# A change to a kernel

A Trainium2 kernel in Tile. Each change is traced through the code before it is run; then its result is given, and at the end why.

## The inputs

From the reference program:

~~~python
D_MODEL = 1024
BATCH = 1
SEQ = 1024
DEPTH = 1
DEC_BATCH = 1
DEC_SEQ = 64
PAST_LEN = 1024
CHUNK = 64
N_PREV_CHUNKS = 8
BAND_PAST = N_PREV_CHUNKS * CHUNK
BAND = BAND_PAST + CHUNK
HEAD_DIM = 64
H_A = 8
H_B = 8
WIDTH_A = H_A * HEAD_DIM
WIDTH_B = H_B * HEAD_DIM
MIX_WIDTH = WIDTH_A + WIDTH_B
IN_COLS = 3 * WIDTH_A + 3 * WIDTH_B + H_B
REL_CLIP = 128
Q_BLOCK = 128
N_MEM = 256
H_M = 4
HEAD_DIM_M = D_MODEL // H_M
D_FF = 2816
CONV_W = 3
EPS = 1e-6
kernel_name = "hybrid_chunk_band_fox_stream_step"
_drawn_inputs = setup_inputs
def setup_inputs(seed: int = 0) -> dict:
    key = jax.random.key(seed)
    ks = jax.random.split(key, 32)
    f32 = jnp.float32
    L = DEPTH
    la = min(BAND_PAST, PAST_LEN)
    def nrm(k, shape, scale=1.0):
        return jax.random.normal(k, shape, f32) * scale
    def gain(k, shape):
        return 1.0 + 0.1 * nrm(k, shape)
    return {
        'x_prompt': nrm(ks[0], (BATCH, SEQ, D_MODEL)),
        'x_sample': nrm(ks[1], (DEC_BATCH, DEC_SEQ, D_MODEL)),
        'cache_a_k': nrm(ks[2], (L, DEC_BATCH, la, H_A, HEAD_DIM)),
        'cache_a_v': nrm(ks[3], (L, DEC_BATCH, la, H_A, HEAD_DIM)),
        'cache_b_k': nrm(ks[4], (L, DEC_BATCH, PAST_LEN, H_B, HEAD_DIM)),
        'cache_b_v': nrm(ks[5], (L, DEC_BATCH, PAST_LEN, H_B, HEAD_DIM)),
        'cache_b_logf': jax.nn.log_sigmoid(3.0 + nrm(ks[6], (L, DEC_BATCH, PAST_LEN, H_B))),
        'cache_mem_k': nrm(ks[7], (L, DEC_BATCH, N_MEM, H_M, HEAD_DIM_M)),
        'cache_mem_v': nrm(ks[8], (L, DEC_BATCH, N_MEM, H_M, HEAD_DIM_M)),
        'state_conv': nrm(ks[9], (L, DEC_BATCH, CONV_W - 1, D_FF)),
        'mem_prompt': nrm(ks[10], (BATCH, N_MEM, D_MODEL)),
        'w_in': nrm(ks[11], (L, D_MODEL, IN_COLS), D_MODEL ** -0.5),
        'b_f': 3.0 + 0.1 * nrm(ks[12], (L, H_B)),
        'g_qa': gain(ks[13], (L, HEAD_DIM)),
        'g_ka': gain(ks[14], (L, HEAD_DIM)),
        'rel_bias': nrm(ks[15], (L, H_A, 2 * REL_CLIP + 1), 0.1),
        'g_qb': gain(ks[16], (L, HEAD_DIM)),
        'g_kb': gain(ks[17], (L, HEAD_DIM)),
        'w_o': nrm(ks[18], (L, MIX_WIDTH, D_MODEL), MIX_WIDTH ** -0.5),
        'g_norm1': gain(ks[19], (L, D_MODEL)),
        'g_norm2': gain(ks[20], (L, D_MODEL)),
        'g_mem': gain(ks[21], (L, D_MODEL)),
        'w_mq': nrm(ks[22], (L, D_MODEL, D_MODEL), D_MODEL ** -0.5),
        'w_mkv': nrm(ks[23], (L, D_MODEL, 2 * D_MODEL), D_MODEL ** -0.5),
        'g_mq': gain(ks[24], (L, HEAD_DIM_M)),
        'g_mk': gain(ks[25], (L, HEAD_DIM_M)),
        'w_mo': nrm(ks[26], (L, D_MODEL, D_MODEL), D_MODEL ** -0.5),
        'g_norm3': gain(ks[27], (L, D_MODEL)),
        'w_up': nrm(ks[28], (L, D_MODEL, 2 * D_FF), D_MODEL ** -0.5),
        'w_conv': nrm(ks[29], (L, CONV_W, D_FF), CONV_W ** -0.5),
        'b_conv': nrm(ks[30], (L, D_FF), 0.02),
        'w_down': nrm(ks[31], (L, D_FF, D_MODEL), D_FF ** -0.5),
    }
def setup_inputs(seed=0):
    import zlib
    import numpy as np
    out = dict(_drawn_inputs(seed))
    spreads = {}
    factors = {'cache_b_logf': 2.864,
     'g_qa': 7.228,
     'rel_bias': 8.0,
     'g_norm2': 4.99,
     'g_mq': 4.36,
     'b_conv': 5.477}
    for name, (base, spread) in spreads.items():
        noise = np.random.default_rng([zlib.crc32(name.encode()), seed]).standard_normal(out[name].shape)
        drawn = base * np.exp(spread * noise) if base else spread * noise
        out[name] = __import__('jax').numpy.asarray(drawn.astype(out[name].dtype))
    for name, factor in factors.items():
        out[name] = (out[name] * factor).astype(out[name].dtype)
    return out
~~~

## The kernel

This version passes the check below. Parts that the changes do not touch are left out, as marked.

~~~python
from contextlib import ExitStack
import concourse.bass as bass
import concourse.tile as tile
from concourse import mybir
from concourse._compat import with_exitstack
F32 = mybir.dt.float32
F32R = mybir.dt.float32r
ACT = mybir.ActivationFunctionType
ALU = mybir.AluOpType
AX = mybir.AxisListType
PSUM = bass.MemoryType.PSUM
DRAM = bass.MemoryType.DRAM
P = 128
T = 1024
S = 64
N = T + S
D = 1024
KT = 8
NT = T // P
NF = 22
# ... lines 21 to 29 stand in the diff
BIG = 3e38
SPLIT = ((0, 0), (0, 1), (1, 0))
CHUNKS = ((0, 384), (384, 384), (768, 320))
H, Q = N // 2, N // 4
ROWS = (0, 4, 1, 5, 2, 6, 3, 7)
NG = NF // 2
@with_exitstack
def hybrid_step(ctx: ExitStack, tc: tile.TileContext, i: dict, o: dict):
    nc = tc.nc
    act, dve, pool, pe = nc.scalar, nc.vector, nc.gpsimd, nc.tensor
    def f32(ap):
        return ap.bitcast(F32)
    act.preload_act_table_set("natural_log_exp_and_others")
    const = ctx.enter_context(tc.tile_pool(name="const", bufs=1, side="left"))
    dram = ctx.enter_context(tc.tile_pool(name="dram", bufs=1, space=DRAM))
    ident = const.tile([P, P], F32, name="ident")
    pool.memset(ident, 0.0)
    pool.affine_select(out=ident, in_=ident, compare_op=ALU.not_equal, fill=1.0, base=0,
                       pattern=[[-1, P]], channel_multiplier=1)
    gcol = const.tile([P, 4, KT], F32, name="gcol")
    mhalf = const.tile([P, 4], F32, name="mhalf")
    dve.memset(mhalf, -0.5)
# ... lines 52 to 58 stand in the diff
    negc = dram.tile([8, T], F32, name="negc")
    negs = dram.tile([8, N], F32, name="negs")
    def rsq(pl, ms, out, n, rows=P):
        y = pl.tile([rows, n], F32, name="rsq_y", bufs=3)
        a = pl.tile([rows, n], F32, name="rsq_a", bufs=3)
        act.activation(y, ms, ACT.Ln)
        act.activation(y, y, ACT.Exp, scale=-0.5)
        dve.tensor_tensor(a, ms, y, op=ALU.mult)
        dve.scalar_tensor_tensor(a, a, -0.5, y, op0=ALU.mult, op1=ALU.mult)
        dve.scalar_tensor_tensor(out, a, 1.5, y, op0=ALU.add, op1=ALU.mult)
    small = ctx.enter_context(tc.tile_pool(name="small", bufs=1, side="left"))
# ... lines 70 to 75 left out
    msum, rmem, emem = (small.tile([P, 2], F32, name=x) for x in ("msum", "rmem", "emem"))
# ... lines 77 to 80 left out
    ps = banks.enter_context(tc.tile_pool(name="ps", bufs=1, space=PSUM))
    wk = right.enter_context(tc.tile_pool(name="wk", bufs=1, side="right"))
    heads = ExitStack()
    wa = heads.enter_context(tc.tile_pool(name="wa", bufs=1, side="right"))
    def bank(tag):
        return ps.tile([P, 512], F32, name=tag, bufs=1 if tag in ("tq", "O") else 2)
    left = ExitStack()
    xp = left.enter_context(tc.tile_pool(name="xp", bufs=1, side="left"))
    wp = left.enter_context(tc.tile_pool(name="wp", bufs=1, side="left"))
    x2 = [xp.tile([P, KT, T], F32R, name=f"x{n}") for n in ("hi", "lo")]
    xs = xp.tile([P, KT, 2, S], F32R, name="xs")
    def load_w(p, k):
        nw = 392 if p == 0 else 384
        raw = wp.tile([P, 392], F32, name="wraw", bufs=4)
        nc.sync.dma_start(raw[:, :nw], i["w0"][k] if p == 0 else i["w1"][p - 1, k])
        return raw
    def split_w(p, k, raw):
        nw = 392 if p == 0 else 384
        hi = wp.tile([P, 392], F32R, name="whi", bufs=12)
        lo = wp.tile([P, 392], F32R, name="wlo", bufs=12)
        act.copy(hi[:, :nw], raw[:, :nw])
        e = dve if k % 2 and (p == 0 or k > 3) else pool
        e.tensor_tensor(lo[:, :nw], raw[:, :nw], f32(hi[:, :nw]), op=ALU.subtract)
        return hi, lo
    def split_x(hi, lo, raw, k):
        if k % 2:
            pool.tensor_scalar(hi, raw, gcol[:, 0, k:k + 1], 1.0, op0=ALU.mult, op1=ALU.mult)
        else:
            act.activation(hi, raw, ACT.Copy, scale=gcol[:, 0, k:k + 1])
        dve.scalar_tensor_tensor(lo, raw, gcol[:, 0, k:k + 1], f32(hi), op0=ALU.mult, op1=ALU.subtract)
    def mem_stats():
        for t in range(2):
            xn = wk.tile([P, N], F32, name="s", bufs=4)
            nc.sync.dma_start(xn[:, :D], i["mem"][t * P:(t + 1) * P])
            act.activation(xn[:, :D], xn[:, :D], ACT.Square, scale=1.0 / 32, accum_out=msum[:, t:t + 1])
        dve.tensor_scalar(msum, msum, EPS, None, op0=ALU.add)
        rsq(wk, msum, rmem, 2)
        dve.tensor_scalar(emem, msum, EPS, None, op0=ALU.mult)
# ... lines 119 to 123 left out
    def stats(t):
# ... lines 125 to 128 left out
        act.activation(xn[:rows, :D], xn[:rows, :D], ACT.Square, scale=1.0 / 32, accum_out=ssq[:rows, t:t + 1])
    def stats_end(t0, t1):
        ms = wk.tile([P, 9], F32, name="ms1", bufs=2)
        n = t1 - t0
        dve.tensor_scalar(ms[:, :n], ssq[:, t0:t1], EPS, None, op0=ALU.add)
        rsq(wk, ms[:, :n], rstd1[:, t0:t1], n)
        dve.tensor_scalar(eps1[:, t0:t1], ms[:, :n], EPS, None, op0=ALU.mult)
    def load_x(c, z):
# ... lines 137 to 141 left out
        nc.sync.dma_start(raw, i["xT"][4 * z:4 * z + 4, :, c * 256:c * 256 + n].rearrange("k p t -> p k t"))
# ... lines 143 to 146 left out
    def columns(c, z, raw=None):
        raw = raw or load_x(c, z)
# ... lines 149 to 156 left out
    def load_x0(a, b):
        nc.sync.dma_start(xraws[a // 4][:, a % 4:a % 4 + b - a], i["xT"][a:b, :, 0:256].rearrange("k p t -> p k t"))
    load_x0(0, 2)
    nc.sync.dma_start(gcol, i["gcol"].rearrange("n p k -> p n k"))
# ... lines 161 to 164 left out
    for k in (4, 6):
        raw = wa.tile([P, T], F32, name="bias", bufs=2)[:, :784].rearrange("p (k c) -> p k c", k=2)
# ... lines 167 to 172 left out
    for k in range(KT):
# ... lines 174 to 185 left out
    class Group:
        def __init__(self):
            self.kh = wa.tile([P, 2, 256], F32R, name="kh", bufs=5)
            self.kl = wa.tile([P, 2, 256], F32R, name="kl", bufs=5)
            self.v = wa.tile([P, 2, 2, 2, 64], F32R, name="v", bufs=5)
            self.q = wa.tile([P, 2, 256], F32R, name="q", bufs=2)
    groups = {}
    def squares(src, rows):
        sq = wk.tile([P, 256], F32, name="sq", bufs=2)
        act.activation(sq[:rows], src, ACT.Square, scale=0.125)
        return sq
    def qk_norm(p, sq, raw, eps_ap, rows):
        kind = p // 4
        m = wa.tile([P, 4], F32, name="m", bufs=3)
        r = wa.tile([P, 4], F32, name="r", bufs=3)
# ... lines 201 to 212 left out
    def gained(hi, lo, src, g, rows=slice(0, P)):
        act.activation(hi, src, ACT.Copy, scale=g)
        dve.scalar_tensor_tensor(lo, src[rows], g[rows], f32(hi[rows]), op0=ALU.mult, op1=ALU.subtract)
# ... lines 216 to 243 left out
        raw = wa.tile([P, 256], F32, name="qkraw", bufs=2)
# ... lines 245 to 273 left out
    def proj_sample(p, subs):
# ... lines 275 to 279 left out
        sm = wa.tile([S, 392], F32, name="sm", bufs=1)
# ... lines 281 to 300 left out
    def forget():
# ... lines 302 to 308 left out
        def logs():
# ... lines 310 to 316 left out
            dve.tensor_tensor(z, z, c, op=ALU.subtract)
            dve.scalar_tensor_tensor(lf.rearrange("p t h -> p (t h)"), fl, 0.0, z, op0=ALU.min, op1=ALU.subtract)
            nc.sync.dma_start(o["logf"][0:T].rearrange("(t p) h -> p t h", p=P), lf[:, 0:NT])
            nc.sync.dma_start(o["logf"][T:N], lf[:S, NT])
        def turned(c0):
            nonlocal lt
            if c0 == 0:
                lt = wk.tile([P, N], F32, name="s", bufs=4)
            tp = bank("tq").rearrange("p (a b) -> p a b", a=4)
            n = min(4, 9 - c0)
            for t in range(c0, c0 + n):
                pe.transpose(tp[:8, t - c0], lf[:, t], ident)
            if n == 4:
                dve.tensor_copy(lt[:8, c0 * P:c0 * P + 512], tp[:8].rearrange("p t n -> p (t n)"))
            else:
                dve.tensor_copy(ls, tp[:8, 0, :S])
        def scan(n):
            nonlocal lt, cs
            cs = wk.tile([P, N], F32, name="s", bufs=4)
            if n == N:
                lt = wk.tile([P, N], F32, name="s", bufs=4)
                nc.sync.dma_start(lt[:8, 0:T], i["clogf"])
                dve.tensor_copy(lt[:8, T:N], ls)
            dve.tensor_tensor_scan(cs[:8, :n], lt[:8, :n], lt[:8, :n], 0.0, op0=ALU.add, op1=ALU.bypass)
            dve.tensor_scalar(lt[:8, :n], cs[:8, :n], -1.0, None, op0=ALU.mult)
            nc.sync.dma_start(negc if n == T else negs, lt[:8, :n])
        def back(n):
            tp = bank("tq").rearrange("p (a b) -> p a b", a=4)
            tf = tp.rearrange("p a b -> p (a b)")
            if n == T:
# ... lines 347 to 349 left out
            else:
                pe.transpose(tf[:S, 0:8], cs[:8, T:N], ident[:8, :8])
                ev = tf[:S, 0:8].rearrange("p (q two) -> p q two", two=2)
                dve.tensor_copy(stok[0:S], ev[:, :, 0])
                act.copy(stok[S:P], ev[:, :, 1])
        return [[logs]] + [[lambda a=a: turned(a)] for a in (0, 4, 8)] + [[lambda: scan(T)], [lambda: back(T), lambda: scan(N)], [lambda: back(N)]]
# ... lines 356 to 358 left out
    def load_bias(p):
        for h in range(2):
            if p < 4:
                t = wa.tile([P, T], F32, name="bias", bufs=2)[:, :640]
# ... lines 363 to 367 left out
            else:
                t = wa.tile([P, T], F32, name="bias", bufs=2)
                head = 2 * (p - 4) + h
                nc.sync.dma_start(t, negc[head:head + 1].broadcast_to([P, T]))
            bias[p, h] = t
    mixes = {}
    class Attn:
# ... lines 375 to 383 left out
        def score(self, j):
# ... lines 385 to 389 left out
            if p >= 4:
                head = 2 * (p - 4) + h
                pool.tensor_scalar(s[:, :n], bias[p, h][:, :n], ctok[:, t, head:head + 1], 1.0, op0=ALU.add, op1=ALU.mult)
# ... lines 393 to 400 left out
            for kg in range(w0 // 2, t // 2 + 1):
# ... lines 402 to 404 left out
                for m, kk in enumerate((groups[p, kg].kh, groups[p, kg].kl)):
                    pe.matmul(sp[:, a:a + (k1 - k0) * P], q, kk[:, h, src], start=m == 0, stop=m == 1)
            mx = wk.tile([P, 1], F32, name="mx", bufs=4)
            sm = wk.tile([P, 1], F32, name="ssum", bufs=4)
            dve.tensor_tensor_reduce(out=s[:, :n], in0=sp[:, off:off + n], in1=b, scale=-1.0, scalar=BIG,
                                     op0=ALU.add, op1=ALU.min, accum_out=mx)
            act.activation(s[:, :n], s[:, :n], ACT.Exp, bias=mx, scale=-1.0, accum_out=sm)
            dve.reciprocal(sm, sm)
            if j or p < 4:
                pool.tensor_scalar(s[:, :n], s[:, :n], sm, 1.0, op0=ALU.mult, op1=ALU.mult)
            else:
                act.activation(s[:, :n], s[:, :n], ACT.Copy, scale=sm)
        def values(self):
# ... lines 418 to 424 left out
            for n, ch in enumerate(chunks):
# ... lines 426 to 429 left out
        def turn(self, ch, j):
# ... lines 431 to 444 left out
            act.copy(hi[:, f:f + n, j], pt[:, f:f + n])
            dve.tensor_tensor(lo[:, f:f + n, j], pt[:, f:f + n], f32(hi[:, f:f + n, j]), op=ALU.subtract)
        def sum(self, ch):
# ... lines 448 to 453 left out
            for b in sorted(ch, key=lambda b: (b != self.full[0], b)):
                cols = slice(0 if b <= a1 else 1, 2 if b >= b0 else 1)
                hi, lo, x = self.pts[b]
                for m, pt in enumerate((hi, lo)):
                    pe.matmul(op[:, cols], groups[p, b // 2].v[:, b % 2, h].rearrange("p a d -> p (a d)"),
                              pt[:, x, cols], start=b == self.full[0] and m == 0, stop=b == self.last and m == 1)
# ... lines 460 to 477 stand in the diff
        va = late.pop(0).values() if late else []
        if todo:
            late.append(todo.pop(0))
        ns, ts = [x for x, _ in turns], [x for _, x in turns]
# ... lines 482 to 490 left out
    def scale_gain():
        dve.tensor_scalar(gd[:, :, 0], gd[:, :, 0], 0.125, None, op0=ALU.mult)
# ... lines 493 to 497 left out
    for p, np_ in zip(PAIRS, PAIRS[1:] + (None,)):
# ... lines 499 to 503 left out
        for t in range(NT):
            subs = substeps(p == 0 and t < SLOW) if p or t != 1 else []
            if p == 0 and t in early:
                ahead, behind = early[t]()
                subs = ahead + subs + behind
            if t == 0:
                subs = extra[:1] + subs[:2] + extra[1:] + subs[2:]
                extra = []
            elif forgetting:
                subs += forgetting.pop(0)
            if t % 2 == 0 and t:
                todo += [Attn(p, t // 2 - 1, h) for h in range(2)]
            if p == 0 and t < 2:
                opened = products(p, t) if t == 0 else opened
                if t:
                    pj, main = products(p, t)
                    weave([f for two in zip(opened[1], main) for f in two], subs)
                    turns += [proj(p, 0, opened[0]), proj(p, 1, pj)]
            else:
                pj, main = products(p, t)
                weave(main, subs)
# ... lines 525 to 535 left out
        subs = substeps()
        todo += [Attn(p, 3, h) for h in range(2)]
        turns.append(proj_sample(p, subs))
        if np_:
            nextw += [split_w(np_, k, rawq.pop(0)) for k in range(4, 6)]
            extra = [lambda p=np_, k=k, w=nextw, r=rawq.pop(0): w.append(split_w(p, k, r)) for k in range(6, KT)]
        if p == 0:
            forgetting = forget()
    left.close()
    late_left, mixing = ExitStack(), ExitStack()
    wr = late_left.enter_context(tc.tile_pool(name="wr", bufs=1, side="left", reuse_waits="tile"))
    left = ExitStack()
    mp = left.enter_context(tc.tile_pool(name="mp", bufs=1, side="left", reuse_waits="tile"))
    kmd = dram.tile([4, 2, P, 256], F32, name="kmd")
    vmd = dram.tile([2, P, T], F32, name="vmd")
    mraw = [mp.tile([P, 4, 256], F32, name="mwraw", bufs=4) for _ in range(2)]
    for z in range(2):
        nc.sync.dma_start(mraw[z], i["memT"][4 * z:4 * z + 4].rearrange("k p t -> p k t"))
    mem = [mp.tile([P, KT, 256], F32R, name=f"m{n}") for n in ("hi", "lo")]
# ... lines 555 to 561 stand in the diff
        wraw[n, z] = raw
    def split_wm(n, y):
        raw = wraw[n, y // 2][:, 2 * (y % 2):2 * (y % 2) + 2]
# ... lines 565 to 571 stand in the diff
        if c == 0:
            mpj[n, t] = bank("pj")
        for m in range(6 * c, 6 * c + 6):
            k, (a, b) = m // 3, SPLIT[m % 3]
            mm = pe.matmul(mpj[n, t][:, :256], mem[a][:, k, t * P:(t + 1) * P], wm[n][k // 2][b][:, k % 2], start=m == 0, stop=m == 3 * KT - 1)
# ... lines 577 to 579 left out
    def mem_end(n, t):
        pj = mpj.pop((n, t))[:, :256]
        kv = mp.tile([P, 256], F32, name="kv", bufs=3)
        kvs[n, t] = kv
        rows_ = slice(t * P, (t + 1) * P)
        cols = slice((n % 4) * 256, (n % 4 + 1) * 256)
        if n < 4:
            ms = mp.tile([P, 1], F32, name="mms", bufs=2)
# ... lines 588 to 595 stand in the diff
            act.activation(kv, pj, ACT.Copy, scale=rmem[:, t:t + 1])
            nc.sync.dma_start(o["mv"][rows_, cols], kv)
            nc.sync.dma_start(vmd[t, :, cols], kv)
    def mem_turn(n, t):
        kv = kvs.pop((n, t))
        if n < 4:
# ... lines 602 to 604 left out
            kt = mp.tile([P, 2, P], F32, name="kt", bufs=2)
            dve.tensor_copy(kt, tq[:, 0:2])
            nc.sync.dma_start(kmd[n].rearrange("d p t -> p d t")[:, :, t * P:(t + 1) * P], kt)
    class Sample:
        def __init__(self, p):
            self.p = p
            self.ctx = 512 if p < 4 else T
            self.nc = self.ctx // 512
            self.ck, self.cv = (i["cak"], i["cav"]) if p < 4 else (i["cbk"], i["cbv"])
        def load(self):
            p, n = self.p, self.ctx + S
            self.qd = mq.tile([S, 4, P], F32, name="sqd", bufs=2)
            nc.sync.dma_start(self.qd.rearrange("t h d -> t (h d)"), sqk[p])
            self.vraw = mq.tile([S, 2, 64], F32, name="svn", bufs=2)
# ... lines 619 to 627 left out
            for h in range(2):
                raw = mq.tile([P, T], F32, name="kraw", bufs=3)[:, :self.ctx]
                nc.sync.dma_start(raw, self.ck[2 * (p % 4) + h])
                self.kraw.append(raw)
            for c in range(self.nc):
                raw = mq.tile([P, 4, 2, 64], F32, name="vraw", bufs=3)
                nc.sync.dma_start(raw.rearrange("p k h d -> p (k h d)"), self.cv[p % 4, c])
                self.craw.append(raw)
        def prep(self):
            p = self.p
            self.vn = mq.tile([S, 2, 2, 64], F32R, name="svh", bufs=2)
            dve.tensor_copy(self.vn[:, :, 0], self.vraw)
            pool.tensor_tensor(self.vn[:, :, 1], self.vraw, f32(self.vn[:, :, 0]), op=ALU.subtract)
# ... lines 641 to 643 left out
            self.z = zq[SAMPLES.index(p) % 2]
            self.q = self.z[:, 0:4:3]
            self.kn = [mq.tile([P, 2, S], F32R, name=f"skn{x}", bufs=2) for x in range(2)]
            gained(self.q, self.z[64:, 0:4:3], tq[:, 0:2, :S], gd[:, p // 4, 0:1], slice(64, P))
            gained(self.kn[0], self.kn[1], tq[:, 2:4, :S], gd[:, p // 4, 1:2])
            if p >= 4:
                b = self.s
                pool.tensor_scalar(b, b, stok[:, p - 4:p - 3], 1.0, op0=ALU.add, op1=ALU.mult)
                for h in range(2):
                    r = slice(h * S, h * S + S)
                    pool.affine_select(out=b[r, T:N], in_=b[r, T:N], compare_op=ALU.is_ge, fill=NEG, base=0,
                                       pattern=[[-1, S]], channel_multiplier=1)
        def splitk(self, h):
            k = self.kraw.pop(0)
            for c in range(self.nc):
                raw = k[:, c * 512:(c + 1) * 512]
                hi = mq.tile([P, 512], F32R, name="kchi", bufs=4)
                lo = mq.tile([P, 512], F32R, name="kclo", bufs=4)
                act.copy(hi, raw)
                dve.tensor_tensor(lo, raw, f32(hi), op=ALU.subtract)
                self.kc[h, c] = hi, lo
        def splitv(self):
            for c in range(self.nc):
                raw = self.craw.pop(0)
                v = mq.tile([P, 4, 2, 2, 64], F32R, name="vc", bufs=3)
                act.copy(v[:, :, :, 0], raw)
                pool.tensor_tensor(v[:, :, :, 1], raw, f32(v[:, :, :, 0]), op=ALU.subtract)
                self.vc.append(v)
        def score(self):
# ... lines 673 to 684 left out
            dve.tensor_tensor_reduce(out=b[:, :n], in0=sf[:, :n], in1=b[:, :n], scale=-1.0, scalar=BIG,
                                     op0=ALU.add, op1=ALU.min, accum_out=mx[:, 0:1])
            dve.tensor_tensor_reduce(out=b[:, n:n + S], in0=sn[:, 0, :S], in1=b[:, n:n + S], scale=-1.0, scalar=BIG,
                                     op0=ALU.add, op1=ALU.min, accum_out=mx[:, 1:2])
            n += S
            m1 = wk.tile([P, 1], F32, name="mx", bufs=4)
# ... lines 691 to 698 stand in the diff
            last = c == self.nc
            rows_, n = (S, 1) if last else (P, 4)
            pt = bank("PT").rearrange("p (a b) -> p a b", a=4)
            hi = wk.tile([P, 4, 2, P], F32R, name="pth", bufs=2)[:, :, c % 2]
            lo = wk.tile([P, 4, 2, P], F32R, name="ptl", bufs=2)[:, :, c % 2]
            for x in range(n):
                pe.transpose(pt[:rows_, x], self.s[:, (4 * c + x) * P:(4 * c + x) * P + rows_], ident)
            act.copy(hi[:rows_, :n], pt[:rows_, :n])
            dve.tensor_tensor(lo[:rows_, :n], pt[:rows_, :n], f32(hi[:rows_, :n]), op=ALU.subtract)
            self.pt[c] = hi, lo
        def sum(self, c):
# ... lines 710 to 716 left out
                    pe.matmul(self.op, self.pt[c][m][:rows_, x], v[:rows_, x].rearrange("p h a d -> p (h a d)"),
                              start=c == 0 and x == 0 and m == 0, stop=last and m == 1)
            if last:
                t = wk.tile([P, 64], F32, name="st", bufs=2)
# ... lines 721 to 728 stand in the diff
            for h in range(2):
                act.copy(smix[h * 64:(h + 1) * 64, self.p], tq[:64, 0, h * S:(h + 1) * S])
    units = [(n, t) for n in range(8) for t in range(2)]
    line = []
    for u, (n, t) in enumerate(units):
# ... lines 734 to 749 left out
    def step(n, subs):
        weave(line[:n], subs)
        del line[:n]
    for z in range(2):
        load_wm(0, z)
    splits = [lambda k=k: split_mem(k) for k in range(KT)] + [lambda: split_wm(0, 0), lambda: split_wm(0, 1), lambda: load_wm(1, 0), lambda: load_wm(1, 1)]
    weave(substeps(), splits)
    for n in LEFT[1:-1]:
# ... lines 758 to 760 left out
    rest = ExitStack()
    mq = rest.enter_context(tc.tile_pool(name="mq", bufs=1, side="right", reuse_waits="tile"))
    samples = [Sample(p) for p in SAMPLES]
    samples[0].load()
    smix = mq.tile([P, 8, S], F32, name="smix")
    zq = [mq.tile([P, 4, S], F32R, name=f"sq{x}") for x in range(2)]
    for x in range(2):
        pool.memset(f32(zq[x][:, 1:3]), 0.0)
    step(LEFT[-1], [samples[0].prep, lambda: samples[0].splitk(0), lambda: samples[0].splitk(1)])
    srcs = [i[n][m][:, 4 * c:4 * c + 4] for n, ms in (("w_o", range(8)), ("w_mq", range(8)), ("w_mo", ROWS), ("w_mo", ROWS)) for m in ms for c in range(2)]
    class Stream:
        def __init__(self, pl):
            self.pl, self.raws, self.tiles, self.n = pl, [], {}, 0
        def fetch(self):
            while len(self.raws) < 3 and self.n + len(self.raws) < len(srcs):
                raw = self.pl.tile([P, 4, P], F32, name="raw", bufs=3)
                nc.sync.dma_start(raw, srcs[self.n + len(self.raws)])
                self.raws.append(raw)
        def upto(self, n):
            while self.n < min(n, len(srcs)):
                raw = self.raws.pop(0)
                hi = self.pl.tile([P, 4, P], F32R, name="hi", bufs=4)
                lo = self.pl.tile([P, 4, P], F32R, name="lo", bufs=4)
                act.copy(hi, raw)
                (dve if self.n >= 48 else pool).tensor_tensor(lo, raw, f32(hi), op=ALU.subtract)
                self.tiles[self.n] = hi, lo
                self.n += 1
                self.fetch()
        def done(self, j):
            self.tiles.pop(j)
            self.upto(j + 5)
    def gemm(out, j, x, chunk, end):
        c0, cn = chunk
        def piece(k):
            w = stream.tiles[j + k // 4]
            for n, (a, b) in enumerate(SPLIT):
                pe.matmul(out()[:, :cn], w[a][:, k % 4], x[b][k][:, c0:c0 + cn], start=k == 0 and n == 0, stop=k == KT - 1 and n == 2)
            if end and k % 4 == 3:
                stream.done(j + k // 4)
        return [lambda k=k: piece(k) for k in range(KT)]
    class Product:
        def __init__(self, j, x, c, end, tag="pj"):
            self.tag, self.t = tag, None
            self.pieces = gemm(self.out, j, x, CHUNKS[c] if isinstance(c, int) else c, end)
        def out(self):
# ... lines 806 to 812 stand in the diff
    stream.fetch()
    mixr = []
    def parts(pl, name):
        return [[pl.tile([P, N + 4], F32R, name=f"{name}{x}{k}")[:, :N] for k in range(KT)] for x in range(2)]
# ... lines 817 to 843 stand in the diff
            nxt.load()
        new, fin = [], []
        if cur:
            new = [cur.score, cur.splitv]
        if nxt:
            fin = [nxt.prep, lambda: nxt.splitk(0), lambda: nxt.splitk(1)]
        subs = new[:1] + old[:2] + new[1:] + old[2:-1] + fin[:1] + old[-1:] + fin[1:]
        main = line[:PER[x]]
# ... lines 852 to 857 stand in the diff
        if cur:
            c = cur.nc
            old = [lambda z=z, u=cur: u.turn(z) for z in range(2)] + [lambda u=cur: u.sum(0)]
            old += ([lambda u=cur: u.turn(2), lambda u=cur: u.sum(1)] if c == 2 else [])
            old += [lambda u=cur, c=c: u.sum(c), cur.out]
    act.copy(ha[0][:, :, T:N], smix)
    dve.tensor_tensor(ha[1][:, :, T:N], smix, f32(ha[0][:, :, T:N]), op=ALU.subtract)
    rest.close()
    right.close()
    xd = dram.tile([8, P, N], F32, name="x2d")
    hb = ctx.enter_context(tc.tile_pool(name="hb", bufs=1, side="right", reuse_waits="tile"))
    pl = ctx.enter_context(tc.tile_pool(name="pl", bufs=1, side="right", reuse_waits="tile"))
# ... lines 870 to 872 left out
    hq = queries.enter_context(tc.tile_pool(name="hq", bufs=1, side="right", reuse_waits="tile"))
    BUFS = {"qhi": 2, "qlo": 2, "kvraw": 2, "s": 3}
    def tmp(tag, shape):
        if tag in ("vSh", "vSl"):
            return pl.tile([P, 2, Q], F32R, name=tag)[:, :, :shape[2]]
        return pl.tile(shape, F32R, name=tag, bufs=BUFS.get(tag, 1))
    def row(tag, n=384):
        shape = [P, 2, 384] if tag in ("qhi", "qlo", "sq", "pth", "ptl") else [P, 2, Q if tag in ("vSh", "vSl") else 256]
        return f32(tmp(tag, shape)).rearrange("p a b -> p (a b)")[:, :n]
    deferred = []
    def take():
        r = deferred[:]
        deferred.clear()
# ... lines 886 to 898 stand in the diff
                dve.tensor_tensor(xo, g.t[:, :cn], xr, op=ALU.add)
                nc.sync.dma_start(out[m, :, c0:c0 + cn], xo)
# ... lines 901 to 907 stand in the diff
                act.activation(sq, xo, ACT.Square, scale=1.0 / 32)
                pool.tensor_tensor(acc[c][:, :cn], acc[c][:, :cn], sq, op=ALU.add)
            if m == KT - 1:
                deferred.append((4, lambda c=c: after(c, acc[c])))
    e2 = hb.tile([P, 9], F32, name="e2")
    dve.memset(e2, 1.0)
    h2 = [[t[:, k] for k in range(KT)] for t in (hq.tile([P, KT, N], F32R, name=x) for x in ("hhi", "hlo"))]
    def after_o(c, acc):
        c0, cn = CHUNKS[c]
        st = bank("PT").rearrange("p (t z) -> p t z", z=2)
        for t in range(3):
# ... lines 919 to 925 stand in the diff
    dve.tensor_scalar(gq, gq, 1.0 / 16, None, op0=ALU.mult)
    mixing.close()
    halves_ = ExitStack()
    fp = late_left.enter_context(tc.tile_pool(name="fp", bufs=1, side="left", reuse_waits="tile"))
    gp_ = halves_.enter_context(tc.tile_pool(name="gp", bufs=1, side="left", reuse_waits="tile"))
    def half_row(n, dt=F32R):
        return fp.tile([P, H], dt, name=f"f{n}")[:, :H]
    oT = [[[half_row(8 * p + k) if z == 0 else gp_.tile([P, H], F32R, name=f"g{8 * p + k}")[:, :H] for k in range(KT)] for p in range(2)]
# ... lines 934 to 942 left out
    def split_kv(h, what):
        raw = kvraw.pop((h, what))
        kv[h, what] = [tmp(what + x, [P, 2, 256]) for x in "hl"]
        act.copy(kv[h, what][0], raw)
        pool.tensor_tensor(kv[h, what][1], raw, f32(kv[h, what][0]), op=ALU.subtract)
    class Mem:
        def __init__(self, h, c):
            self.h, self.c = h, c
            self.c0, self.cn = CHUNKS[c]
            self.rows = [min(P, self.cn - t * P) for t in range(3)]
            self.parts = [(0, 384, "P")] if c < 2 else [(0, 256, "P"), (256, 320, "S")]
        def query(self):
            self.q = [tmp(x, [P, 2, 384]) for x in ("qhi", "qlo")]
            self.sq = f32(tmp("sq", [P, 2, 384]))
            h, cn = self.h, self.cn
            r = []
            for d in range(2):
                g = Product(16 + 4 * h + 2 * d, h2, self.c, self.c == 2)
                def end(d=d, g=g):
                    g = g.t[:, :cn]
                    act.activation(self.q[0][:, d, :cn], g, ACT.Copy, scale=gq[:, d:d + 1])
                    dve.scalar_tensor_tensor(self.q[1][:, d, :cn], g, gq[:, d:d + 1], f32(self.q[0][:, d, :cn]),
                                             op0=ALU.mult, op1=ALU.subtract)
                    act.activation(self.sq[:, d, :cn], g, ACT.Square, scale=1.0 / 16)
                    if d:
                        pool.tensor_tensor(self.sq[:, 0, :cn], self.sq[:, 0, :cn], self.sq[:, 1, :cn], op=ALU.add)
                r += g.pieces[:-1] + [lambda g=g, end=end: (g.pieces[-1](), end())]
            return r
        def norm(self):
            st = bank("PT").rearrange("p (t z) -> p t z", z=2)
            ms = pl.tile([P, 3], F32, name="ms", bufs=2)
            self.r = pl.tile([P, 3], F32, name="r", bufs=2)
            for t, rows in enumerate(self.rows):
                pe.matmul(st[:rows, t], self.sq[:, 0, t * P:t * P + rows], ones[:, 0:2], start=True, stop=True)
            if self.rows[2] < P:
                dve.memset(ms, 1.0)
                dve.tensor_tensor(ms[:, 0:2], st[:, 0:2, 0], e2[:, 3 * self.c:3 * self.c + 2], op=ALU.add)
                dve.tensor_tensor(ms[:S, 2:3], st[:S, 2, 0:1], e2[:S, 8:9], op=ALU.add)
            else:
                dve.tensor_tensor(ms, st[:, 0:3, 0], e2[:, 3 * self.c:3 * self.c + 3], op=ALU.add)
            rsq(pl, ms, self.r, 3)
# ... lines 984 to 999 left out
        def soft(self, t):
            rows, mx, sp = self.rows[t], self.mx[t], self.sps[t]
            sm = pl.tile([P, 1], F32, name="sm", bufs=4)
            s = self.s[t] = f32(tmp("s", [P, 256]))
            r = self.r[:rows, t:t + 1]
            dve.tensor_scalar(mx[:rows], mx[:rows], r, -1.0, op0=ALU.mult, op1=ALU.mult)
            act.activation(s[:rows], sp[:rows], ACT.Exp, bias=mx[:rows], scale=r, accum_out=sm[:rows])
            dve.reciprocal(sm[:rows], sm[:rows])
            pool.tensor_scalar(s[:rows], s[:rows], sm[:rows], 1.0, op0=ALU.mult, op1=ALU.mult)
        def turn(self, t):
# ... lines 1010 to 1012 left out
            rows, cn = self.rows[t], self.cn
            for b in range(2):
                pe.transpose(self.pts[b][:, t * P:t * P + rows], self.s[t][:rows, b * P:(b + 1) * P], ident[:rows, :rows])
            if t == 2:
                for b in range(2):
                    act.copy(self.p2[0][:, b, :cn], self.pts[b][:, :cn])
                    dve.tensor_tensor(self.p2[1][:, b, :cn], self.pts[b][:, :cn], f32(self.p2[0][:, b, :cn]), op=ALU.subtract)
        def value(self, d):
# ... lines 1021 to 1028 left out
            for z in range(2):
                a, b = max(self.c0, z * H), min(self.c0 + self.cn, z * H + H)
                if a < b:
                    hi, lo = (oT[z][x][2 * self.h + d][:, a - z * H:b - z * H] for x in range(2))
                    act.copy(hi, op[:, a - self.c0:b - self.c0])
                    dve.tensor_tensor(lo, op[:, a - self.c0:b - self.c0], f32(hi), op=ALU.subtract)
# ... lines 1035 to 1048 left out
    for n, u in enumerate(mems):
        h, c = u.h, u.c
        a, b = (mems[n - 1] if n else None), (mems[n - 2] if n > 1 else None)
        subs = attending(a, b) + take()
        def move(h, what):
            split_kv(h, what)
            x = kinds.index((h, what)) + 2
            if x < len(kinds):
                load_kv(*kinds[x])
        if c == 0:
            subs.append((8, lambda: move(h, "kP")))
        elif c == 1:
            subs += [(5, lambda: move(h, "vP")), (14, lambda: move(h, "kS"))]
        else:
            subs.append((8, lambda: move(h, "vS")))
        place(u.query(), subs)
    queries.close()
    hr = ctx.enter_context(tc.tile_pool(name="hr", bufs=1, side="right", reuse_waits="tile"))
# ... lines 1067 to 1092 left out
    def two_parts(hi, lo, t, e=None):
        act.copy(hi, t)
        (e or dve).tensor_tensor(lo, t, f32(hi), op=ALU.subtract)
    def gained_parts(m, hi, lo, x):
        act.activation(hi, x, ACT.Copy, scale=g3[m])
        dve.scalar_tensor_tensor(lo, x, g3[m], f32(hi), op0=ALU.mult, op1=ALU.subtract)
# ... lines 1099 to 1101 left out
    for w, m in enumerate(ROWS):
        x = long_row("qhi")
        nc.sync.dma_start(x, x1d[m, :, 0:H])
        for q in range(2):
            n = 2 * w + q
            g = Product(32 + 2 * w, oT[0], (q * Q, Q), q == 1)
            subs = [(at - 8 * n, f) for at, f in last if 0 <= at - 8 * n < 8] + take()
# ... lines 1109 to 1116 left out
    ps = ctx.enter_context(tc.tile_pool(name="ps2", bufs=1, space=PSUM, reuse_waits="tile"))
# ... lines 1118 to 1134 left out
        act.activation(y, y, ACT.Exp, scale=-0.5)
# ... lines 1136 to 1142 left out
        return stream.pl.tile([P, 4, P], F32 if tag == "raw" else F32R, name=tag, bufs=3 if tag == "raw" else 4).rearrange("p k c -> p (k c)")
# ... lines 1144 to 1147 left out
    raws = Slots([lambda: f32(flat("kvraw"))] * 2 + [lambda: stream_place("raw")] * 3 + [lambda x=x: f32(flat(x)) for x in ("vSh", "vSl")])
# ... lines 1149 to 1175 left out
        hi, lo = ops[n, what] = parts_.take()
# ... lines 1177 to 1206 left out
            t = t12[j] = f32(pl.tile([P, 2, Q], F32R, name=("vSh", "vSl")[j % 2])).rearrange("p a b -> p (a b)")
# ... lines 1208 to 1234 left out
    gr = late_left.enter_context(tc.tile_pool(name="gr", bufs=1, side="left", reuse_waits="tile"))
# ... lines 1236 to 1255 left out
    def add(out, w, t, op=ALU.add):
        dve.tensor_tensor(halves(out), both(w), halves(t), op=op)
# ... lines 1258 to 1359 left out
    raws = Slots([lambda: f32(flat("kvraw"))] * 2 + [lambda: stream_place("raw")] * 3)
# ... lines 1361 to 1379 left out
    def prepare_down(s):
# ... lines 1381 to 1383 left out
        S = sums[f]
# ... lines 1385 to 1399 left out
        left = {"M2": "A12", "M1": "A11", "M3": "A12", "M7": "A22", "M4": "A22"}.get(what)
        left = a[left] if left else S
# ... lines 1402 to 1559 left out
~~~

## The check

Each version is built for the chip and then run in the instruction-level simulator with its race detector on. The run must end, and the outputs must be finite and agree with the reference within bounds. A version can fail by a data race, a semaphore race, a deadlock, NaN or inf, wrong values, a read of memory that it has not written, or a refusal by the build. The simulator fills memory that was never written with NaN and refuses most reads of bytes that still belong to an earlier tile. Tile gives a tile its slot at its first write; tiles of one tag take their slots in the order in which the code first writes them, while other ready work may be reordered; a deadlock over slots is found when the kernel is built.

## Change 1, to the kernel above

~~~diff
--- before.py
+++ after.py
@@ -21,9 +21,10 @@
 PAIRS = (0, 1, 2, 3, 4, 5, 6, 7)
 SAMPLES = (4, 7, 5, 6, 0, 1, 3, 2)
 SLOW = 7
-LEFT = (0, 7, 7, 7, 7)
-PER = (9, 9, 8, 7, 4, 0, 0, 0, 0)
-EARLY = {6: (0,), 7: (1,), 8: (2, 3)}
+LEFT = (0, 7, 7, 7, 6)
+PER = (8, 8, 8, 7, 6, 0, 0, 0, 0)
+STAGE, MIXES = 4, {6: 4, 7: 4}
+EARLY = {7: (0,), 8: (1, 2)}
 WARM = 20
 EPS = 1e-6
 NEG = -1e30
@@ -52,7 +53,7 @@
     gk = const.tile([P, 2, 64], F32, name="gk")
     gd = const.tile([P, 2, 2], F32, name="gd")
     bfb = const.tile([P, 8], F32, name="bfb")
-    mixd = dram.tile([2, 8, P, T], F32, name="mixd")
+    mixd = dram.tile([8, P, T], F32, name="mixd")
     sqk = dram.tile([8, S, 512], F32, name="sqk")
     sv = dram.tile([8, S, P], F32, name="sv")
     rows = dram.tile([8, P, 769], F32, name="rows")
@@ -460,18 +461,14 @@
             if ch[-1] != self.last:
                 return
             if h == 0:
-                mixes[p, g] = wa.tile([P, 256], F32, name="mix")
+                mixes[p, g] = wa.tile([P, 256], F32, name="mix", bufs=2)
             mix = mixes[p, g]
             tmp = wa.tile([64, 256], F32, name="otmp", bufs=2)
             of = op.rearrange("p a b -> p (a b)")
             act.copy(tmp, of[64:])
             dve.tensor_tensor(mix[h * 64:(h + 1) * 64], of[:64], tmp, op=ALU.add)
             if h == 1:
-                hi, lo = (wa.tile([P, 256], F32R, name=x) for x in ("mixh", "mixl"))
-                act.copy(hi, mix)
-                pool.tensor_tensor(lo, mix, f32(hi), op=ALU.subtract)
-                for z, part in enumerate((hi, lo)):
-                    nc.sync.dma_start(mixd[z, p, :, g * 256:(g + 1) * 256], f32(part))
+                nc.sync.dma_start(mixd[p, :, g * 256:(g + 1) * 256], mix)
     todo, late, turns, ends, extra, held = [], [], [], [], [], []
     def substeps(slow=False):
         sc = todo[0].scores() if todo else []
@@ -555,7 +552,9 @@
     gmk = mp.tile([P, 256], F32, name="gmk")
     nc.sync.dma_start(gmk, i["g_mk"].broadcast_to([P, 256]))
     def split_mem(k):
-        gained(mem[0][:, k], mem[1][:, k], mraw[k // 4][:, k % 4], gcol[:, 3, k:k + 1])
+        raw, g = mraw[k // 4][:, k % 4], gcol[:, 3, k:k + 1]
+        act.activation(mem[0][:, k], raw, ACT.Copy, scale=g)
+        dve.scalar_tensor_tensor(mem[1][:, k], raw, g, f32(mem[0][:, k]), op0=ALU.mult, op1=ALU.subtract)
     def load_wm(n, z):
         raw = mp.tile([P, 4, 256], F32, name="mwraw", bufs=4)
         nc.sync.dma_start(raw.rearrange("p k c -> p (k c)"), i["w_mkv"][n, z])
@@ -565,7 +564,7 @@
         hi = mp.tile([P, 2, 256], F32R, name="mwhi", bufs=6)
         lo = mp.tile([P, 2, 256], F32R, name="mwlo", bufs=6)
         act.copy(hi, raw)
-        (dve if y % 2 else pool).tensor_tensor(lo, raw, f32(hi), op=ALU.subtract)
+        pool.tensor_tensor(lo, raw, f32(hi), op=ALU.subtract)
         wm.setdefault(n, []).append((hi, lo))
     wraw, wm, mpj = {}, {}, {}
     def mem_piece(n, t, c):
@@ -588,8 +587,8 @@
             r = mp.tile([P, 1], F32, name="mr", bufs=2)
             sq = wk.tile([P, 256], F32, name="sq", bufs=2)
             act.activation(sq, pj, ACT.Square, scale=1.0 / 16, accum_out=ms)
-            dve.tensor_scalar(ms, ms, emem[:, t:t + 1], None, op0=ALU.add)
-            rsq(mp, ms, r, 1)
+            pool.tensor_scalar(ms, ms, emem[:, t:t + 1], 1.0, op0=ALU.add, op1=ALU.mult)
+            pool.tensor_tensor(r, ms, mhalf[:, 0:1], op=ALU.pow)
             dve.scalar_tensor_tensor(kv, pj, r, gmk, op0=ALU.mult, op1=ALU.mult)
             nc.sync.dma_start(o["mk"][rows_, cols], kv)
         else:
@@ -691,8 +690,8 @@
             sm = wk.tile([P, 1], F32, name="ssum", bufs=4)
             dve.tensor_tensor(m1, mx[:, 0:1], mx[:, 1:2], op=ALU.min)
             act.activation(b[:, :n], b[:, :n], ACT.Exp, bias=m1, scale=-1.0, accum_out=sm)
+            self.r = sm
             dve.reciprocal(sm, sm)
-            pool.tensor_scalar(b[:, :n], b[:, :n], sm, 1.0, op0=ALU.mult, op1=ALU.mult)
         def turn(self, c):
             if c == 0:
                 self.pt = {}
@@ -721,8 +720,8 @@
                 self.u = wk.tile([P, 64], F32, name="su", bufs=2)
                 for h in range(2):
                     r = slice(h * S, h * S + S)
-                    act.copy(t[r], self.op[r, h * P + 64:h * P + P])
-                    dve.tensor_tensor(self.u[r], self.op[r, h * P:h * P + 64], t[r], op=ALU.add)
+                    act.activation(t[r], self.op[r, h * P + 64:h * P + P], ACT.Copy, scale=self.r[r])
+                    dve.scalar_tensor_tensor(self.u[r], self.op[r, h * P:h * P + 64], self.r[r], t[r], op0=ALU.mult, op1=ALU.add)
         def out(self):
             tq = bank("PT").rearrange("p (a b) -> p a b", a=4)
             pe.transpose(tq[:64, 0], self.u, ident)
@@ -806,7 +805,8 @@
             if self.t is None:
                 self.t = bank(self.tag)
             return self.t
-    ORDER = [(0, 0), (0, 1), (1, 0), (1, 1), (0, 2), (1, 2)] + [(m, c) for m in range(2, 8) for c in range(3)]
+    EARLIEST = [(0, 0), (0, 1), (1, 0)]
+    ORDER = [(1, 1), (0, 2), (0, 0), (1, 2), (0, 1), (2, 0), (1, 0)] + [(m, c) for m in range(2, 8) for c in range(3)][1:]
     x1d = dram.tile([8, P, N], F32, name="x1d")
     stream = Stream(wr)
     early_x = wr.tile([P, 384], F32, name="x0")
@@ -817,27 +817,35 @@
     def open_left():
         left.close()
         ha = mixing.enter_context(tc.tile_pool(name="ha", bufs=1, side="left", reuse_waits="tile"))
+        stage = rest.enter_context(tc.tile_pool(name="stage", bufs=1, side="left", reuse_waits="tile"))
         tiles = [ha.tile([P, KT, N], F32R, name=x) for x in ("ahi", "alo")]
         mixr.extend([t[:, k] for k in range(KT)] for t in tiles)
-        for c0, cn in CHUNKS:
-            for z, t in enumerate(tiles):
-                n = min(cn, T - c0)
-                nc.sync.dma_start(f32(t[:, :, c0:c0 + n]), mixd[z, :, :, c0:c0 + n].rearrange("k p t -> p k t"))
-        return tiles
+        raws = {}
+        def load_mix(k):
+            raws[k] = stage.tile([P, T], F32, name="mraw", bufs=STAGE)
+            nc.sync.dma_start(raws[k], mixd[k])
+        def split_mix(k):
+            act.copy(mixr[0][k][:, 0:T], raws[k])
+            (pool if k % 2 else dve).tensor_tensor(mixr[1][k][:, 0:T], raws[k], f32(mixr[0][k][:, 0:T]), op=ALU.subtract)
+            if k + STAGE < KT:
+                load_mix(k + STAGE)
+        for k in range(STAGE):
+            load_mix(k)
+        return tiles, [lambda k=k: split_mix(k) for k in range(KT)]
     def early_product(n):
-        m, c = ORDER[n]
+        m, c = EARLIEST[n]
         g = Product(2 * m, mixr, c, False)
         cols = slice(c * 384, c * 384 + 384)
-        x = mq.tile([P, 384], F32, name="x1", bufs=2)
+        x = mq.tile([P, 384], F32, name="x1") if n % 2 else early_x
         nc.sync.dma_start(x, i["xT"][m, :, cols])
         def end():
             dve.tensor_tensor(x, g.t[:, :384], x, op=ALU.add)
             nc.sync.dma_start(x1d[m, :, cols], x)
         return g.pieces[:-1] + [lambda: (g.pieces[-1](), end())]
-    old, ha = [], None
+    old, mix_splits, ha = [], [], None
     for x in range(len(samples) + 1):
         if not line and ha is None:
-            ha = open_left()
+            ha, mix_splits = open_left()
         cur = samples[x] if x < len(samples) else None
         nxt = samples[x + 1] if x + 1 < len(samples) else None
         if nxt:
@@ -852,6 +860,8 @@
         del line[:PER[x]]
         if x == min(EARLY) - 1:
             stream.upto(4)
+        subs = mix_splits[:MIXES.get(x, 0)] + subs if x in EARLY else subs + mix_splits[:MIXES.get(x, 0)]
+        del mix_splits[:MIXES.get(x, 0)]
         for n in EARLY.get(x, ()):
             main += early_product(n)
         weave(main, subs) if main else place(subs, [])
@@ -886,13 +896,15 @@
         return r
     def project(j, x, order, done, res, out, nxt, gi, accs, after):
         acc = [row(tag) for tag in accs]
+        begun = set()
         for n, (m, c) in enumerate(order):
             c0, cn = CHUNKS[c]
-            xr = row("qhi", 768)
-            xr, xo = xr[:, 0:cn], xr[:, 384:384 + cn]
-            if n < done:
+            if (m, c) in done:
+                xo = row(("vPh", "vPl", "vSl")[done.index((m, c))])
                 nc.sync.dma_start(xo, out[m, :, c0:c0 + cn])
             else:
+                xr = row("qhi", 768)
+                xr, xo = xr[:, 0:cn], xr[:, 384:384 + cn]
                 nc.sync.dma_start(xr, res[m, :, c0:c0 + cn])
                 g = Product(j + 2 * m, x, c, c == 2)
                 yield g
@@ -901,7 +913,8 @@
             hi, lo = (nxt[z][m][:, c0:c0 + cn] for z in range(2))
             act.activation(hi, xo, ACT.Copy, scale=gcol[:, gi, m:m + 1])
             dve.scalar_tensor_tensor(lo, xo, gcol[:, gi, m:m + 1], f32(hi), op0=ALU.mult, op1=ALU.subtract)
-            if m == 0:
+            if c not in begun:
+                begun.add(c)
                 act.activation(acc[c][:, :cn], xo, ACT.Square, scale=1.0 / 32)
             else:
                 sq = row("qlo", cn)
@@ -919,7 +932,7 @@
             rows = min(P, cn - t * P)
             pe.matmul(st[:rows, t], acc[:, t * P:t * P + rows], ones[:, 0:2], start=True, stop=True)
             dve.tensor_scalar(e2[:rows, 3 * c + t:3 * c + t + 1], st[:rows, t, 0:1], EPS, EPS, op0=ALU.add, op1=ALU.mult)
-    for g in project(0, mixr, ORDER, 4, i["xT"], x1d, h2, 1, ("kSh", "kSl", "vSh"), after_o):
+    for g in project(0, mixr, ORDER, EARLIEST, i["xT"], x1d, h2, 1, ("kSh", "kSl", "vSh"), after_o):
         place(g.pieces, take())
     gq = hb.tile([P, 2], F32, name="gq")
     nc.sync.dma_start(gq, i["g_mq"])
~~~

### Trace

**Step 1, the diff in order.**
- Constants: `LEFT`, `PER`, `EARLY` are retuned; `STAGE, MIXES` are new.
- `mixd` loses its hi/lo axis. The head end stores the plain `mix`, now with two buffers; tags `mixh` and `mixl` go.
- `split_mem` is written out instead of calling `gained`; `split_wm` always subtracts on `pool`.
- `mem_end` uses a GpSimd add and `pow` with `mhalf` in place of `rsq`.
- `Sample.score` keeps `self.r = sm` and drops the normalisation of `b`; `Sample.sum` scales by `self.r`.
- `EARLIEST` is new and `ORDER` is permuted.
- `open_left` adds pool `stage`, tag `mraw`, and returns eight split closures. `early_product` uses `early_x` and a single `x1`.
- The sample loop inserts `mix_splits` into `subs`.
- `project` takes a list `done`, loads finished blocks into `vPh`, `vPl`, `vSl`, and tracks `begun`.

**Step 2, `mixd`.** The writer stores `mixd[p, :, g*256:(g+1)*256]` for each pair and group. The reader is `nc.sync.dma_start(raws[k], mixd[k])`, shape [128,1024] on both sides. Both accesses go through one DRAM tile, so the dependency is tracked. Two `mix` slots: each is allocated at h == 0, its last reader is the store at h == 1.

**Step 3, memory keys.** `gained` did an ACT Copy with scale, then a `dve` multiply-subtract; the inline version issues the same pair with the same operands. In `mem_end`, `ms` comes from the ACT accumulator, then `pool` adds `emem` and raises to -0.5. All of `ms`, `r`, `mhalf`, `emem` lie in SBUF, so the ban on GpSimd access to PSUM stated on the Trainium skill's PSUM page is kept; `pj` is read only by ACT and DVE. `mhalf` is filled by `dve.memset(mhalf, -0.5)` at the start. The Trainium skill does not list `pow` for GpSimd; the constant's existing presence shows no user in the printed lines, which leaves a small risk.

**Step 4, late normalisation.** Rows of `b` are (head, token), and `self.op` has the same 128 rows, because the transposed weights are the stationary operand. So `self.r[r]` with r = 0:64 or 64:128 is the right scalar. ACT gives t = op_lo·r, DVE gives op_hi·r + t: equal to the old sum. DVE has one PSUM tensor, `self.op`, and one SBUF tensor `t[r]` on the same partitions. Does `ssum` outlive its slot? One is taken per sample; `cur.score` of the next sample precedes `old`'s sums, so two of four slots are live.

**Step 5, `ORDER`.** The head holds (1,1),(0,2),(0,0),(1,2),(0,1),(2,0),(1,0); the tail is 18 pairs minus (2,0), 17. Total 24, each once. Weights: (1,1) uses tiles 2,3. (0,2) uses 0,1, then `done(0)` and `done(1)` run `upto(5)` and `upto(6)`, making 4,5 in the freed slots. (1,2) uses 2,3 and makes 6,7. (2,0) finds 4,5. The finished blocks (0,0),(0,1),(1,0) need no weights. Is any first accumulation missed? First for c=1 is (1,1), c=2 is (0,2), c=0 is (0,0); `begun` gives each a Square straight into `acc`. Each (7,c) remains last for its chunk.

**Step 6, done blocks.** `row("vPh")` is [P,2,256] flattened to 512, cut to 384; all three blocks have cn = 384. `vSl` is [P,544], cut likewise. `acc` holds `kSh`, `kSl`, `vSh`, so no tag collides, and `split_kv` writes its own tiles of those tags later in the `mems` loop. A second call of `project` with an integer `done` would raise, but no other is printed; w_mo runs through its own `Product(32 + 2 * w, ...)`.

**Step 7, `line`.** 16 units with four `mem_piece` calls each (3·8 = 24 matmul steps, six per piece) suggest 64 entries; the building lines are left out. `LEFT[1:]` gives 7+7+7+6 = 27 and `PER` 8+8+8+7+6 = 37: exactly 64. The old sums were 28+37 = 65, a slice with one spare. So at x=5 `line` is empty and `open_left` runs.

**Step 8, splits against early products.** At x=6 `subs` ends with splits 0 to 3, run by `place(subs, [])`. Each then loads k+4 into the slot just read. `upto(4)` also runs at x=6. At x=7 `main` has 8 pieces of (0,0); `subs` is splits 4 to 7, then 2 of the current sample and 5 of sample p=3 (one chunk), 11 in all. Would piece 4 be issued before split 4 writes `mixr[.][4]`? The body of `weave` is left out; an even spread puts about five subs ahead of piece 4 and nine ahead of piece 7, against needs of one and four. At x=8 all eight splits stand. Chunks 0 and 1 end at column 768, within 0:T; columns T:N come after the loop, before chunk 2.

**Step 9, `early_x`.** Product 0 uses it at x=7, product 2 at x=8; product 1 uses `x1`. The reload waits on the earlier store through tile tracking. It lies in `wr`, allocated before and still open.

**Step 10, space at x=5 to 8.**
- `ha`: 2·8·1088·4 = 69632; `stage`: 4·4096 = 16384.
- `wr`: 6144 + 8192 + 8192 + 1536 = 24064.
- `mq`: `sqd` 4096, `svn` 1024, `kraw` 12288, `vraw` 6144, `svh` 2048, `skn` 2048, `kchi`/`kclo` 16384, `vc` 12288, `smix` 2048, `sq0`/`sq1` 2048, `x1` 1536: 61952.
- `wk`: `s` 17408, `sq` 2048, `pth`/`ptl` 16384, `st`/`su` 1024, scalars about 800: about 37700.

The sum is about 209700 bytes. `const` and `small` add roughly 2100: about 211800 against about 208 KiB. Some tiles are in left-out lines, so it cannot be closed exactly. With the old second `x1` buffer (1536 more) this estimate would exceed the limit.

**Step 11, pool nesting.** Left side: `wr`, `ha`, `stage`. `rest.close()` drops `stage`, then `mq`; `mixing.close()` drops `ha` later. The order is last in, first out.

**Step 12, weighing.** No ordering or value fault appears. The riskiest new access is a piece of (0,0) reading `mixr[.][4]`, which `subs = mix_splits[:MIXES.get(x, 0)] + subs if x in EARLY` puts behind its split. The tight SBUF total is the main doubt, and a refusal by the build would be met first. The forecast is a pass.

Verdict before the run: it passes the check (chance of passing: 70 in 100).

### Result

The version passed the check.

## Why change 1 passed

A near version read memory that it had not written, or went out of bounds:

~~~text
RuntimeError: Attempt to read data for sbuf tensor ahi_10346 (id: 1875) accessed memory that's potentially conflicting with
  - mhi_8715 (line 551, id: 1549)
~~~

From that version to this one:

~~~diff
--- before.py
+++ after.py
@@ -861,5 +861,5 @@
         if x == min(EARLY) - 1:
             stream.upto(4)
-        subs += mix_splits[:MIXES.get(x, 0)]
+        subs = mix_splits[:MIXES.get(x, 0)] + subs if x in EARLY else subs + mix_splits[:MIXES.get(x, 0)]
         del mix_splits[:MIXES.get(x, 0)]
         for n in EARLY.get(x, ()):
~~~

The risk lay at x = 7. Early product (0,0) is issued there as eight pieces, and piece k reads `mixr[.][k]`. `MIXES, {6: 4, 7: 4}` leaves splits 4 to 7 for that same step, so piece 4 needs `split_mix(4)` issued before it.

`subs = mix_splits[:MIXES.get(x, 0)] + subs if x in EARLY` places the four splits ahead of the seven sample steps.

The near version used `subs +=`, which put split 4 eighth of eleven. With an even spread, about five sub-steps precede piece 4, so the matmul was issued before that part of `ahi` had been written.

The message fits: `open_left` closes `left` and then opens `ha` on the left side. A read of unwritten `ahi` bytes therefore meets `mhi`, a tile of the closed `mp` pool. The message names only the tensors; that the reader is a matmul of (0,0) follows from the diff, since the changed line alters only x = 7, where (0,0) is the only early product.

The deciding rule comes from the check and the message: a tile gets its slot at its first write (here split 0, so the slot alone does not protect the later parts), and a read issued earlier in program order has no producer to wait for. How `weave` spreads steps is not printed. Behaviour on a chip: not run.

The trace in hindsight. Step 8 decided it: splits 4 to 7 come first among 2 + 5 + 4 = 11 sub-steps, so about five precede piece 4 (11·4/8 = 5.5), where one is needed. Step 8 rested on the left-out body of `weave`, step 7 on the left-out building of `line`, step 10 on left-out tiles. The pass settles that the build accepts `ALU.pow` on `pool`, the doubt of step 3, and that the SBUF total of step 10 fits. The trace named no second fault.

To carry over. When producers and consumers of one tile are interleaved from two lists, count how many producer steps precede each consumer in issue order; a tile framework orders a read only behind writes already issued.
